# A change to a kernel

A Trainium2 kernel in raw Bass. Each change is traced through the code before it is run; then its result is given, and at the end why.

## The inputs

From the reference program:

~~~python
D_MODEL = 2048
BATCH = 1
SEQ = 256
DEPTH = 1
GRID_W = 64
CTX_LEN = 256
HEAD_DIM = 128
NA_HEADS = 8
RET_HEADS = 8
NA_WIDTH = NA_HEADS * HEAD_DIM
RET_WIDTH = RET_HEADS * HEAD_DIM
MIX_WIDTH = NA_WIDTH + RET_WIDTH
WIN_ROWS = 8
WIN_COLS = 16
RET_CHUNK = 128
ROPE_BASE = 10000.0
N_EXPERTS = 16
EXPERT_FF = 1024
CAPACITY_FACTOR = 2
N_MOD = 6
EPS = 1e-6
NEG_INF = -1e30
KV_COLS = 2 * NA_WIDTH + 2 * RET_WIDTH
IN_COLS = KV_COLS + NA_WIDTH + 2 * RET_WIDTH
LAT_SPLITS = (NA_WIDTH, 2 * NA_WIDTH, 2 * NA_WIDTH + RET_WIDTH, KV_COLS, KV_COLS + NA_WIDTH, KV_COLS + NA_WIDTH + RET_WIDTH)
CTX_KV_SPLITS = (NA_WIDTH, 2 * NA_WIDTH, 2 * NA_WIDTH + RET_WIDTH)
CTX_Q_SPLITS = (NA_WIDTH, NA_WIDTH + RET_WIDTH)
kernel_name = 'hybrid_natten_retention_ecmoe_dit_block'
_drawn_inputs = setup_inputs
def setup_inputs(seed: int = 0) -> dict:
    key = jax.random.key(seed)
    ks = jax.random.split(key, 24)
    f32 = jnp.float32
    def nrm(k, shape, scale):
        return jax.random.normal(k, shape, f32) * scale
    gamma0 = 1.0 - 2.0 ** (-5.0 - jnp.arange(RET_HEADS, dtype=f32))
    decay_logit = jnp.log(gamma0) - jnp.log1p(-gamma0)
    return {
        'x': nrm(ks[0], (BATCH, SEQ, D_MODEL), 1.0),
        'c': nrm(ks[1], (BATCH, D_MODEL), 1.0),
        'ctx': nrm(ks[2], (BATCH, CTX_LEN, D_MODEL), 1.0),
        'c_ctx': nrm(ks[3], (D_MODEL,), 1.0),
        'w_mod': nrm(ks[4], (DEPTH, D_MODEL, N_MOD * D_MODEL), 0.5 * D_MODEL ** -0.5),
        'b_mod': nrm(ks[5], (DEPTH, N_MOD * D_MODEL), 0.02),
        'norm_mix_w': 1.0 + nrm(ks[6], (DEPTH, D_MODEL), 0.02),
        'norm_ffn_w': 1.0 + nrm(ks[7], (DEPTH, D_MODEL), 0.02),
        'w_in': nrm(ks[8], (DEPTH, D_MODEL, IN_COLS), D_MODEL ** -0.5),
        'na_rpb': nrm(ks[9], (DEPTH, NA_HEADS, 2 * WIN_ROWS - 1, 2 * WIN_COLS - 1), 0.1),
        'ret_decay_fwd': decay_logit[None] + nrm(ks[10], (DEPTH, RET_HEADS), 0.1),
        'ret_decay_bwd': decay_logit[None] + nrm(ks[11], (DEPTH, RET_HEADS), 0.1),
        'ret_gn_w': 1.0 + nrm(ks[12], (DEPTH, RET_WIDTH), 0.02),
        'w_out': nrm(ks[13], (DEPTH, MIX_WIDTH, D_MODEL), MIX_WIDTH ** -0.5),
        'w_router': nrm(ks[14], (DEPTH, D_MODEL, N_EXPERTS), D_MODEL ** -0.5),
        'w_gate': nrm(ks[15], (DEPTH, N_EXPERTS, D_MODEL, EXPERT_FF), D_MODEL ** -0.5),
        'w_up': nrm(ks[16], (DEPTH, N_EXPERTS, D_MODEL, EXPERT_FF), D_MODEL ** -0.5),
        'w_down': nrm(ks[17], (DEPTH, N_EXPERTS, EXPERT_FF, D_MODEL), EXPERT_FF ** -0.5),
        'final_norm_w': 1.0 + nrm(ks[18], (D_MODEL,), 0.02),
    }
def setup_inputs(seed=0):
    import zlib
    import numpy as np
    out = dict(_drawn_inputs(seed))
    spreads = {}
    factors = {'b_mod': 3.121,
     'norm_mix_w': 8.0,
     'norm_ffn_w': 8.0,
     'na_rpb': 25.631,
     'ret_gn_w': 8.0,
     'final_norm_w': 8.061}
    for name, (base, spread) in spreads.items():
        noise = np.random.default_rng([zlib.crc32(name.encode()), seed]).standard_normal(out[name].shape)
        drawn = base * np.exp(spread * noise) if base else spread * noise
        out[name] = __import__('jax').numpy.asarray(drawn.astype(out[name].dtype))
    for name, factor in factors.items():
        out[name] = (out[name] * factor).astype(out[name].dtype)
    return out
~~~

## The kernel

This version passes the check below. Parts that the changes do not touch are left out, as marked.

~~~python
from contextlib import ExitStack
import concourse.bass as bass
import numpy as np
from concourse import mybir
F32 = mybir.dt.float32
F32R = mybir.dt.float32r
BF16 = mybir.dt.bfloat16
ALU = mybir.AluOpType
ACT = mybir.ActivationFunctionType
AX_X = mybir.AxisListType.X
P = 128
D = 2048
KC = D // P
# ... lines 14 to 24 left out
BLOCKS = [(kind, g) for fam in (("kn", "qn", "vn"), ("kr", "qr", "vr", "gr")) for g in range(2) for kind in fam]
NB = len(BLOCKS)
NO = D // 512
MOD_BEFORE = 8
# ... lines 29 to 33 left out
MOD_AT = {step: (MOD_BEFORE + n // KC, n % KC) for n, step in enumerate(MOD_STEPS)}
# ... lines 35 to 44 left out
RET_BLOCKS = {9: 0, 13: 1}
# ... lines 46 to 65 left out
def sums_by(b, k):
    return MOD_BEFORE + sum(1 for step in MOD_SUMS if step <= (b, k))
def stream_items():
    items = []
    for i in range(MOD_BEFORE):
# ... lines 71 to 74 left out
    for b in range(PAIRED, NB + NO):
# ... lines 76 to 82 left out
def busy_until(item):
    kind, b, q = item
    if kind == "mod" and b < MOD_BEFORE:
        return 4 * b - (5 if q < 2 else 3)
    if kind == "mod":
        b, k = MOD_STEPS[KC * (b - MOD_BEFORE) + 2 * q + 1]
# ... lines 89 to 125 left out
def build(nc, x, x_cols, cond, w_mod_a, w_mod_b, b_row, w_in, rpb, w_out,
# ... lines 127 to 157 left out
    part = at("part", 156, [2, 512])
# ... lines 159 to 178 left out
    mrow = at("mrow", 186, [2, 512])
# ... lines 180 to 213 left out
    stack = small[:, 160:192]
    sel = small[:, 192:194]
    bcol = small[:, 194:258].rearrange("p (m k) -> p m k", m=4)
    nmc = small[:, 258:274]
    nfc = small[:, 274:290]
    gnc = small[:, 290:298]
    decs = small[:, 298:314]
    cosT = small[:, 314:570].rearrange("p (t d) -> p t d", t=2)
    sinT = small[:, 570:826].rearrange("p (t d) -> p t d", t=2)
    wr = small[:, 826:1082].rearrange("p (k e) -> p k e", k=KC)
    stat = at("stat", 172, [4, 512])
    rstd_b, diag = pb[:, 0, :], pb[:, 1, :]
    wrb = rt[:, 256:512].rearrange("p (k e) -> p k e", k=KC)
    shift_sum, shift_lg = rt[:, 212:228], rt[:, 228:244]
    aff = rt[:, 0:32].rearrange("p (t e) -> p t e", t=2)
    rmax, rsum = rt[:, 32:34], rt[:, 34:36]
    gts = rt[:, 36:68].rearrange("p (t e) -> p t e", t=2)
    sels = rt[:, 68:100].rearrange("p (t e) -> p t e", t=2)
    slotm = rt[:, 100:132].rearrange("p (t e) -> p t e", t=2)
    top8 = rt[:, 132:164]
    eq_b = rt[:, 164:180].bitcast(BF16).rearrange("p (t e) -> p t e", t=2)
    gt_b = rt[:, 180:196].bitcast(BF16).rearrange("p (t e) -> p t e", t=2)
    sel_b = rt[:, 196:212].bitcast(BF16).rearrange("p (t e) -> p t e", t=2)
    bank = [es.enter_context(nc.psum_tensor(f"bank{i}", [P, 512], F32)) for i in range(8)]
    def sem(name):
        return es.enter_context(nc.semaphore(name))
    consts_in = sem("consts_in")
    rows_in = sem("rows_in")
    cond_in = sem("cond_in")
    decay_in = sem("decay_in")
    late_in = sem("late_in")
    fw_in, fw_kept = sem("fw_in"), sem("fw_kept")
    extra_full = sem("extra_full")
    bias_in = sem("bias_in")
    tok_in = [sem(f"tok_in{t}") for t in range(4)]
    ring_full = [sem(f"ring_full{i}") for i in range(12)]
    spare_full = sem("spare_full")
    early_full = sem("early_full")
    half_full = [sem("half_full_a"), sem("half_full_b")]
    acc_zero = sem("acc_zero")
    h_in = sem("h_in")
    out_done = sem("out_done")
    act_link, dve_link, pool_link = sem("act_link"), sem("dve_link"), sem("pool_link")
    squares, folded, token_sq = sem("squares"), sem("folded"), sem("token_sq")
    mean_sq, rstd_ok, diag_ok, rstd_pe, normed = sem("mean_sq"), sem("rstd_ok"), sem("diag_ok"), sem("rstd_pe"), sem("normed")
    rstd_kept = sem("rstd_kept")
    pool_init, c_act = sem("pool_init"), sem("c_act")
    mod_item_used, part_act, part_dve = sem("mod_item_used"), sem("part_act"), sem("part_dve")
    mod_mac = sem("mod_mac")
    mod_small, mod_add, a_ready = sem("mod_small"), sem("mod_add"), sem("a_ready")
    lg_act, lg_dve = sem("lg_act"), sem("lg_dve")
    u_aff, uh_ok, ul_ok = sem("u_aff"), sem("uh_ok"), sem("ul_ok")
    hi_split, lo_split, chunk_used, tile_done = sem("hi_split"), sem("lo_split"), sem("chunk_used"), sem("tile_done")
    ev_act, ev_dve, roped = sem("ev_act"), sem("ev_dve"), sem("roped")
    kq_turned, kq_act, kq_dve = sem("kq_turned"), sem("kq_act"), sem("kq_dve")
    na_score, na_biased, na_exp, na_norm = sem("na_score"), sem("na_biased"), sem("na_exp"), sem("na_norm")
    na_turned, na_pt, na_out, na_mix = sem("na_turned"), sem("na_pt"), sem("na_out"), sem("na_mix")
    powers, masks = sem("powers"), sem("masks")
    ret_score, ret_masked, ret_out, ret_kept = sem("ret_score"), sem("ret_masked"), sem("ret_out"), sem("ret_kept")
    gate_act, ret_var, ret_rstd, ret_gated = sem("gate_act"), sem("ret_var"), sem("ret_rstd"), sem("ret_gated")
# ... lines 274 to 280 stand in the diff
    lg_pe, lg_copied = sem("lg_pe"), sem("lg_copied")
    og_ok, og_pe, tg_ok = sem("og_ok"), sem("og_pe"), sem("tg_ok")
    down_begun = sem("down_begun")
    moe_used, gathered, xg_dve = sem("moe_used"), sem("gathered"), sem("xg_dve")
    gu_act, gu_dve, summed, silu_ok, hid_ok = sem("gu_act"), sem("gu_dve"), sem("summed"), sem("silu_ok"), sem("hid_ok")
    g_pe, g_ok, y_ok, comb, comb_add = sem("g_pe"), sem("g_ok"), sem("y_ok"), sem("comb"), sem("comb_add")
    f_pre, f_out_a = sem("f_pre"), sem("f_out_a")
    gate_sum = sem("gate_sum")
    f_sq_a, f_mean, f_rstd, f_out = sem("f_sq_a"), sem("f_mean"), sem("f_rstd"), sem("f_out")
    items = stream_items()
    n_items = len(items)
    item_at = {it: n for n, it in enumerate(items)}
    slot, fill, fills, free_at = [], [], [0] * 12, [-99] * 12
    for n, item in enumerate(items):
        kind, b, q = item
        usable = [0, 1, 2, 3]
        if n < item_at["w", PAIRED, 0]:
            usable += [4, 5]
        if n < item_at["w", 2, 2]:
            usable += [6, 10, 11]
        if n < item_at["w", 3, 0]:
            usable.append(7)
        s_ = min(usable, key=lambda i: free_at[i])
        free_at[s_] = busy_until(item)
        fills[s_] += 16
        slot.append(s_)
        fill.append(fills[s_])
    def wait_item(eng, item):
        n = item_at[item]
        eng.wait_ge(ring_full[slot[n]], fill[n])
    n_even = [sum((tiles_of(i) + 1) // 2 for i in range(b)) for b in range(NB + 1)]
    def wait_evacuated(eng, b, t):
        if b >= NB:
            eng.wait_ge(h_ready, 2 * (b - NB) + t + 1)
        else:
            eng.wait_ge(ev_dve if t % 2 else ev_act, n_even[b] + t // 2 + 1)
    last_user = {}
    before = {}
    for b in range(NB + NO):
        for t in range(tiles_of(b)):
            before[b, t] = last_user.get(bank_of(b, t)) if b != 1 else None
            last_user[bank_of(b, t)] = (b, t)
    n_tile = [sum(tiles_of(i) - 1 for i in range(b)) for b in range(NB + NO + 1)]
    def wait_projected(eng, b, t):
        if t == tiles_of(b) - 1 or b == 1:
            eng.wait_ge(chunk_used, place(b, KC - 1) + 1)
        else:
            eng.wait_ge(tile_done, n_tile[b] + t + 1)
    kq_blocks = [b for b in range(NB) if BLOCKS[b][0] in ("kr", "qr")]
    n_kq = {b: sum(tiles_of(i) for i in kq_blocks if i < b) for b in kq_blocks}
    n_kk = {b: sum(tiles_of(i) for i in kq_blocks if i < b and BLOCKS[i][0][0] == "k") for b in kq_blocks}
    n_qq = {b: n_kq[b] - n_kk[b] for b in kq_blocks}
    ROPED = 2 * sum(1 for i in kq_blocks if BLOCKS[i][0][1] == "r")
    n_rope = {b: 2 * sum(1 for i in kq_blocks if i < b and BLOCKS[i][0][1] == "r") for b in kq_blocks}
    def wait_turned_read(eng, m):
        for b in kq_blocks:
            if n_kq[b] <= m < n_kq[b] + tiles_of(b):
                if BLOCKS[b][0][0] == "k":
                    eng.wait_ge(kq_dve, n_kk[b] + m - n_kq[b] + 1)
                else:
                    eng.wait_ge(kq_act, n_qq[b] + m - n_kq[b] + 1)
    moe_pairs = [2, 3] + sorted(range(2), key=lambda d: max(free_at[2 * d], free_at[2 * d + 1])) + [4, 5]
    RING = len(moe_pairs)
    def slot_buf(s):
        return ring[:, s, :] if s < 8 else (ring_b if s < 10 else ring_c)[:, s % 2, :]
    def ring_place(i):
        return i - (i > SPLIT) - (i > SPARE) - (i > EARLY) - (i > EXTRA)
    def moe_item(g, ei, i):
        first = isinstance(g, int) and g == ei == 0
        if first and i == EARLY:
            return early[:, :], early_full, 16
        if first and i == SPARE:
            return spare[:, :], spare_full, 16
        n = ring_place(i) if first else i - 4
        d = moe_pairs[n % RING]
        return pair_buf(d), ring_full[2 * d], g * (16 * 8) + (fills[2 * d] + 16 * (2 * ei + n // RING + 1))
    def moe_parts(g, ei, i):
        if isinstance(g, int) and g == ei == 0 and i == SPLIT:
            return [(halves[s].rearrange("p (k c) -> p k c", k=2), half_full[s], 16) for s in range(2)]
        buf, full, count = moe_item(g, ei, i)
        return [(buf.rearrange("p (k c) -> p k c", k=4), full, count)]
    def pair_buf(d):
        both = ring[:, 2 * d:2 * d + 2, :] if d < 4 else (ring_b if d == 4 else ring_c)[:, :, :]
        return both.rearrange("p s c -> p (s c)")
    last_bank = (bank[5], bank[7])
    def is_final(g, ei):
        return isinstance(g, int) and g == ei == 3
    def comb_bank(g, ei, cb, t):
        return (bank[cb] if t else bank[6]) if is_final(g, ei) else bank[6 + t]
    def combine_waits(g, ei):
        return ei < 3 and not (isinstance(g, int) and g == 3 and ei == 2)
    OUT_PIECES = ((1, 0, 512), (1, 512, 1280), (1, 1280, D), (0, 1024, D))
    def mod_acc(i):
        return (tmp[:, 0:2, :] if i == ASIDE else part[:, :, :]).rearrange("p a n -> p (a n)")
    x_v = x[0].rearrange("(t p) d -> t p d", p=P)
    out_v = out[0].rearrange("(t p) d -> t p d", p=P)
    block = es.enter_context(nc.Block())
    @block.sync
# ... lines 379 to 385 stand in the diff
                    sp.wait_ge(mod_item_used, 4 * b0 + q0 + 1)
                elif k0 == "mod":
                    sp.wait_ge(mod_mac, KC * (b0 - MOD_BEFORE) + 2 * q0 + 2)
                else:
                    sp.wait_ge(lo_split, place(b0, 4 * q0 + 3) + 1)
            if kind == "mod" and b < MOD_BEFORE:
                src = w_mod_a[b, q]
            elif kind == "mod":
                src = w_mod_b[b - MOD_BEFORE, q]
            else:
                src = w_in[b, q] if b < NB else w_out[b - NB, q]
            sp.dma_start(slot_buf(slot[n]), src).then_inc(ring_full[slot[n]], 16)
        def expert_item(e, i, at_):
            d = moe_pairs[at_ % RING]
            src = (w_gate, w_up, w_down)[i // 4][bass.ds(e, 1), i % 4]
            sp.dma_start(pair_buf(d), src.rearrange("a p n -> (a p) n")).then_inc(ring_full[2 * d], 16)
        def last_down_item(j):
            s = 2 * moe_pairs[(4 + j // 2) % RING] + j % 2
            sp.dma_start(slot_buf(s), w_down_last[j]).then_inc(ring_full[s], 16)
        sp.wait_ge(chunk_used, CHUNKS * NB)
        sp.dma_start(early[:, :], w_down[0, EARLY - 8]).then_inc(early_full, 16)
        sp.wait_ge(ret_out, 8)
        sp.wait_ge(ret_gated, 2)
        ring_items = [i for i in range(18) if i not in (SPLIT, SPARE, EARLY, EXTRA)]
        for i in ring_items[:RING]:
            d = moe_pairs[ring_place(i)]
            if i == 2:
                sp.wait_ge(masks, 8)
                sp.dma_start(extra_a[:, :, :].rearrange("p a n -> p (a n)"), w_down[0, EXTRA - 8][:, 0:2048]).then_inc(extra_full, 16)
                sp.wait_ge(roped, ROPED)
                sp.wait_ge(ret_mix_a, 4)
                sp.wait_ge(a_ready, MOD_BEFORE + 1)
                sp.dma_start(extra_b[:, :, :].rearrange("p a n -> p (a n)"), w_down[0, EXTRA - 8][:, 2048:3584]).then_inc(extra_full, 16)
            if d < 2:
                for s in (2 * d, 2 * d + 1):
                    _, b0, q0 = items[max(n for n in range(n_items) if slot[n] == s)]
                    sp.wait_ge(lo_split, place(b0, 4 * q0 + 3) + 1)
            if d == 4:
                sp.wait_ge(chunk_used, CHUNKS * (NB + NO))
                sp.dma_start(extra_c[:, :], w_down[0, EXTRA - 8][:, 3584:4096]).then_inc(extra_full, 16)
                for s in range(2):
                    sp.dma_start(halves[s][:, :], w_gate[0, SPLIT][:, 2048 * s:2048 * s + 2048]).then_inc(half_full[s], 16)
            if d == 5:
                sp.wait_ge(r_pe, 1)
            expert_item(0, i, ring_place(i))
        sp.wait_ge(h_sq, 2 * NO)
        sp.wait_ge(r_pe, 1)
        sp.dma_start(spare[:, :], w_up[0, SPARE - 4]).then_inc(spare_full, 16)
        for n in ring_items[RING:]:
            sp.wait_ge(moe_used, ring_items[ring_place(n) - RING] + 1)
            expert_item(n // 12, n % 12, ring_place(n))
        with sp.Fori(0, E - 2) as e:
            for n in range(18, 30):
                sp.wait_ge(moe_used, e * 12 + (n - RING + 1))
                if n in (20, 24, 28):
                    sp.sem_inc(down_begun, 1)
                expert_item(e + n // 12, n % 12, n - 4)
        for i in range(6, 8):
            sp.wait_ge(moe_used, 12 * (E - 1) + i - RING + 1)
            expert_item(E - 1, i, i - 4)
        for j in range(8):
            if j % 2 == 0:
                sp.wait_ge(moe_used, 12 * (E - 1) + 8 + j // 2 - RING + 1)
            last_down_item(j)
            if j == 1:
                sp.dma_start(mrow[0:P:32, 1, :], fw.rearrange("(q n) -> q n", q=4)).then_inc(fw_in, 16)
        for i, (t, c0, c1) in enumerate(OUT_PIECES):
            sp.wait_ge(f_out, i + 1)
            sp.dma_start(out_v[t][:, c0:c1], h2n[:, t, c0:c1]).then_inc(out_done, 16)
        sp.wait_ge(out_done, 16 * (len(OUT_PIECES) + 1))
    @block.tensor
    def _(pe):
        mm = nc.tensor.matmul
        def mod_item(i, q):
            if i >= 2 and q == 0:
                pe.wait_ge(mod_add, i - 1)
# ... lines 462 to 467 left out
        def mod_sums(i):
            if i < MOD_BEFORE:
# ... lines 470 to 472 left out
                for j in range(4):
                    last = mm(bank[6 + i % 2][:, 2 * j:2 * j + 2], part[:, i % 2, P * j:P * j + P], sel, start=True, stop=True)
            else:
                pe.wait_ge(mod_mac, KC * (i - MOD_BEFORE + 1))
                pe.wait_ge(mod_add, i)
# ... lines 478 to 485 left out
            last.then_inc(mod_small, 1)
        def project(b, k, tiles=None):
# ... lines 488 to 490 left out
            if b == NB:
                pe.wait_ge(ml_ok, k + 1)
# ... lines 493 to 515 left out
        def turn_tile(b, i):
# ... lines 517 to 522 left out
            pe.wait_ge(mod_add, sums_by(b + 1, 4 + i))
# ... lines 524 to 543 left out
        def na_values(g, u):
            hn = 4 * g + u // 2
            pe.wait_ge(na_pt, 8 * g + u + 1)
            if u == 1:
                wait_evacuated(pe, 3 * g + 2, 2)
                wait_evacuated(pe, 3 * g + 2, 3)
                pe.wait_ge(mod_add, sums_by(3 * g + 3, 8))
# ... lines 551 to 567 left out
        def ret_values(g, hh):
# ... lines 569 to 575 left out
            if hh == 1:
                pe.wait_ge(mod_add, sums_by(9 + 4 * g, 9))
# ... lines 578 to 582 left out
        def ret_turn(g):
            pe.wait_ge(ret_gated, g + 1)
            pe.wait_ge(mod_add, sums_by(10 + 4 * g, 8))
# ... lines 586 to 617 left out
        for i in range(1, MOD_BEFORE - 1):
# ... lines 619 to 627 left out
        for q in range(4):
            mod_item(MOD_BEFORE - 1, q)
        project(0, KC - 4)
        mod_sums(MOD_BEFORE - 1)
# ... lines 632 to 635 left out
        def turn_stream(cb):
# ... lines 637 to 639 left out
            for t in range(2):
                pe.wait_ge(h_ready, 2 * cb + (2 if cb == NO - 1 else t + 1))
                for i in range(4):
                    k = 4 * cb + i
                    bk = bank[(0 if cb == NO - 1 else 6) + i // 2]
# ... lines 645 to 647 left out
        def router_chunks(j):
            if j == 0:
                pe.wait_ge(a_ready, MOD_BEFORE + 1)
            pe.wait_ge(ht_act, j + 1)
            pe.wait_ge(ht_dve, j + 1)
            for quad in range(4):
                last = mm(bank[4][32 * quad:32 * quad + 32, 0:SEQ], wr_pad[:, 4 * j + quad, :], hTT[:, 4 * j + quad, :],
                          start=j == 0, stop=j == NO - 1)
            return last
        for b in range(PAIRED, NB + NO):
            for k in range(KC):
                if b < NB + NO - 1 or k < KC - LAST:
# ... lines 660 to 682 left out
                if b in RET_BLOCKS:
                    g = RET_BLOCKS[b]
# ... lines 685 to 688 left out
                if prev in RET_BLOCKS and k == 8:
                    ret_turn(RET_BLOCKS[prev])
# ... lines 691 to 696 left out
        for j in range(NO - 1):
            router_chunks(j)
        turn_stream(NO - 1)
        router_chunks(NO - 1).then_inc(lg_pe, 1)
# ... lines 701 to 737 left out
        def combine(g, ei, cb, tiles=(0, 1)):
# ... lines 739 to 873 left out
    def _(act):
# ... lines 875 to 895 left out
        def mod_part(i):
            act.wait_ge(mod_item_used, 4 * i + 4)
            if i >= 2:
                act.wait_ge(mod_small, i - 1)
            a(part[:, i % 2, :], bank[6 + i % 2][:, :], ACT.Copy).then_inc(part_act, 1)
# ... lines 901 to 908 left out
        def evacuate(b):
            kind = BLOCKS[b][0][0]
            for t in range(0, tiles_of(b), 2):
                wait_projected(act, b, t)
                if is_direct(b):
                    if b >= 3:
                        act.wait_ge(na_score, 8)
                    if kind == "k":
# ... lines 917 to 920 left out
                if kind in "kq":
# ... lines 922 to 924 left out
                    elif stage_of(b, t) < 2:
                        act.wait_ge(mod_small, ASIDE + 1)
                else:
                    dst = (vv if kind == "v" else gg)[:, t, :]
                    if kind == "g" and BLOCKS[b][1]:
                        act.wait_ge(ret_gated, 1)
                    if kind == "v" and b == 5:
                        act.wait_ge(na_out, 4)
                    if kind == "v" and b == 8:
                        act.wait_ge(na_out, 8)
                    if kind == "v" and b == 12:
# ... lines 936 to 954 left out
        def gamma_powers(n):
            if n:
                act.wait_ge(masks, n)
# ... lines 958 to 998 left out
        def keep_stream(cb):
            act.wait_ge(h_turned, cb + 1)
            if cb == 0:
                act.wait_ge(ml_ok, KC)
            a(hTT[:, 4 * cb:4 * cb + 2, :], bank[0 if cb == NO - 1 else 6][:, :].rearrange("p (k n) -> p k n", k=2),
# ... lines 1004 to 1006 left out
        for i in range(1, MOD_BEFORE):
            for n in range(4 * i - 3, 4 * i - (i == MOD_BEFORE - 1)):
                ahead(n)
            mod_part(i)
            for n in range(4 * i - (i == MOD_BEFORE - 1), 4 * i + 1):
# ... lines 1012 to 1014 left out
        for m in range(2):
            act.dma_start(mrow[0:P:32, m, :], b_row[m]).then_inc(rows_in, 16)
# ... lines 1017 to 1020 left out
        for b in range(PAIRED, NB + NO):
            prev = b - 1
            for k in range(KC):
                if k == 0 and 0 <= prev < NB:
                    evacuate(prev)
                    if prev in RET_BLOCKS:
                        ret_keep(RET_BLOCKS[prev], 3)
                if prev in RET_BLOCKS and k == 9:
                    ret_mixed(RET_BLOCKS[prev], 0)
                    ret_mixed(RET_BLOCKS[prev], 1)
                if b == NB - 1 and k >= MIX_FROM:
                    mix_upper(k - MIX_FROM)
                if CHUNKS * b + k + AHEAD < CHUNKS * (NB + NO):
# ... lines 1034 to 1051 left out
                if b + 1 in RET_BLOCKS and k == 12:
                    gamma_powers(4 * RET_BLOCKS[b + 1])
                if b in RET_BLOCKS:
                    g = RET_BLOCKS[b]
# ... lines 1056 to 1059 left out
                if b in RET_BLOCKS and k == 13:
                    a(psumm[:, 0:1], mhalf[:, 0:1], ACT.Silu)
                if prev in RET_BLOCKS and k in (1, 2):
# ... lines 1063 to 1074 left out
                if b > NB and k in (3, 4):
                    cb, t = b - 1 - NB, k - 3
                    act.wait_ge(h_ready, 2 * cb + t + 1)
                    a(tmp[:, t, :], h[:, t, 512 * cb:512 * cb + 512], ACT.Square,
                      accum_out=ss[:, 4 * t + cb:4 * t + cb + 1]).then_inc(h_sq, 1)
        for t in range(2):
            act.wait_ge(h_ready, 2 * NO - 1 + t)
            a(tmp[:, t, :], h[:, t, 1536:2048], ACT.Square, accum_out=ss[:, 4 * t + 3:4 * t + 4]).then_inc(h_sq, 1)
        keep_stream(NO - 1)
# ... lines 1084 to 1127 left out
    def _(dve):
# ... lines 1129 to 1158 left out
        def mod_finish(i):
            dve.wait_ge(mod_small, i + 1)
            m = (i - 4) // 2
            if i < MOD_BEFORE:
                for mi in range(2):
                    last = v.tensor_tensor(modc[:, mi, 2 * i:2 * i + 2, :],
                                           bank[6 + i % 2][:, 4 * mi:4 * mi + 4].rearrange("p (k c) -> p k c", c=2),
                                           bcol[:, mi, 2 * i:2 * i + 2].unsqueeze(2).broadcast_to([P, 2, 2]), ALU.add)
                last.then_inc(mod_add, 1)
            elif m in (2, 5):
                if i == MOD_BEFORE:
                    dve.wait_ge(rows_in, 32)
                for half in range(2):
                    r = 32 * (2 * (i % 2) + half)
                    last = v.tensor_tensor(mrow[r:r + 1, m // 3, :], mrow[r:r + 1, m // 3, :], bank[7][r:r + 1, :], ALU.add)
                last.then_inc(mod_add, 1)
            else:
                mi = m - 1
                k0 = 8 * (i % 2)
                v.tensor_tensor(modc[:, mi, k0:k0 + 8, :], bank[7][:, 0:16].rearrange("p (k c) -> p k c", c=2),
                                bcol[:, mi, k0:k0 + 8].unsqueeze(2).broadcast_to([P, 8, 2]), ALU.add).then_inc(mod_add, 1)
        def mod_multiply(i, k):
            if k == 0:
                dve.wait_ge(mod_small, i - 1 if i in (ASIDE, ASIDE + 1) else i)
# ... lines 1183 to 1189 left out
            else:
                dve.wait_ge(mod_mac, KC * (i - MOD_BEFORE) + k)
                ins = v.scalar_tensor_tensor(out=acc, in0=w, scalar=csT[:, k, 0:1], in1=acc, op0=ALU.mult, op1=ALU.add)
            ins.then_inc(mod_mac, 1)
        def norm_scale(i):
            dve.wait_ge(mod_add, i + 1)
# ... lines 1196 to 1207 left out
        def evacuate(b):
            kind = BLOCKS[b][0][0]
            for t in range(1, tiles_of(b), 2):
                wait_projected(dve, b, t)
                if is_direct(b):
                    if b >= 3:
                        dve.wait_ge(na_score, 8)
                    if kind == "k":
# ... lines 1216 to 1219 left out
                if kind in "kq":
# ... lines 1221 to 1223 left out
                    elif stage_of(b, t) < 2:
                        dve.wait_ge(mod_small, ASIDE + 1)
                else:
                    dst = (vv if kind == "v" else gg)[:, t, :]
                    if kind == "v" and b == 5:
                        dve.wait_ge(na_out, 4)
                    if kind == "v" and b == 8:
                        dve.wait_ge(na_out, 8)
                    if kind == "v" and b == 12:
# ... lines 1233 to 1251 left out
            link(v.tensor_reduce(prec[:, n % 4:n % 4 + 1], pb[:, u % 2, :], AX_X, ALU.max))
            v.tensor_scalar(nmax[:, n % 4:n % 4 + 1], prec[:, n % 4:n % 4 + 1], -1.0, None, ALU.mult).then_inc(na_biased, 1)
        def na_normal(g, u):
            n = 8 * g + u
            dve.wait_ge(na_exp, n + 1)
            link(v.reciprocal(prec[:, n % 4:n % 4 + 1], psumm[:, n % 4:n % 4 + 1]))
            v.tensor_scalar(pb[:, u % 2, :], pb[:, u % 2, :], prec[:, n % 4:n % 4 + 1], None, ALU.mult).then_inc(na_norm, 1)
        def ret_mask(g, hh):
            n = 4 * g + hh
            dve.wait_ge(ret_score, n + 1)
            dve.wait_ge(masks, n + 1)
            if n >= 2:
                dve.wait_ge(ret_out, n - 1)
            for kt in range(4):
                o = P * (1 - kt % 2)
                last = v.tensor_tensor(pT[:, hh % 2, kt, :], bank[4 + kt // 2][:, SEQ * (kt % 2):SEQ * (kt % 2) + SEQ],
                                       wmask[:, hh % 2, kt // 2, o:o + SEQ], ALU.mult)
            last.then_inc(ret_masked, 1)
        def head_moments(g, hh):
            n = 4 * g + hh
            dve.wait_ge(ret_kept, n + 1)
            for it in range(2):
                last = v.bn_stats(bst[:, 2 * hh + it, :], pb[:, it, P * hh:P * hh + P])
            last.then_inc(ret_stats, 1)
            dve.wait_ge(ret_stats, n + 1)
            for i in (2 * hh, 2 * hh + 1):
                last = v.bn_aggr(mv[:, i, :], bst[:, i, :])
            link(last)
            v.tensor_scalar(rg[:, 2 * hh:2 * hh + 2], mv[:, 2 * hh:2 * hh + 2, 1], EPS, None, ALU.add).then_inc(ret_var, 1)
        def head_normal(g, hh):
            dve.wait_ge(ret_rstd, 4 * g + hh + 1)
            for it in range(2):
                i = 2 * hh + it
                last = v.tensor_scalar(pb[:, it, P * hh:P * hh + P], pb[:, it, P * hh:P * hh + P], mv[:, i, 0:1],
                                       rg[:, i:i + 1], ALU.subtract, ALU.mult)
            last.then_inc(ret_normed, 1)
        def ret_gate(g):
            dve.wait_ge(gate_act, 2 * g + 2)
            dve.wait_ge(ret_normed, 4 * g + 4)
            v.tensor_tensor(pb[:, :, :], pb[:, :, :], gg[:, :, :], ALU.mult).then_inc(ret_gated, 1)
        def ret_mixed(g, half):
            dve.wait_ge(ret_turned, g + 1)
            dve.wait_ge(ret_mix_a, 2 * g + half + 1)
            hn = 9 + 4 * g + 2 * half
            v.tensor_scalar(mixT[:, hn, :], bank[6 + half][:, SEQ:512], gnc[:, hn - 8:hn - 7], None, ALU.mult).then_inc(ret_mix_d, 1)
        def router_weights():
            link(v.scalar_tensor_tensor(out=a2[:, :], in0=modc[:, 3, :, 0], scalar=1.0, in1=nfc[:, :], op0=ALU.add, op1=ALU.mult))
            link(v.tensor_tensor(wrb, wr[:, :, :], modc[:, 2, :, 0:1].broadcast_to([P, KC, E]), ALU.mult))
            v.tensor_reduce(shift_sum, wrb.rearrange("p k e -> p e k"), AX_X, ALU.add).then_inc(shift_in, 1)
            dve.wait_ge(masks, 8)
            link(v.memset(wr_pad[:, :, :], 0.0))
            link(v.tensor_tensor(wr_pad[:, :, 0:E], wr[:, :, :], a2[:, :].unsqueeze(2).broadcast_to([P, KC, E]), ALU.mult))
            dve.wait_ge(shift_pe, 1)
            v.tensor_copy(shift_lg, bank[6][:, 0:E])
            v.memset(ones_b[:, :], 1.0).then_inc(a_ready, 1)
        def keep_stream(cb):
            dve.wait_ge(h_turned, cb + 1)
            if cb == 0:
                dve.wait_ge(ml_ok, KC)
            src = bank[1 if cb == NO - 1 else 7][:, :].rearrange("p (k n) -> p k n", k=2)
# ... lines 1312 to 1318 stand in the diff
                wait_projected(dve, b, t)
                link(v.tensor_tensor(tmp[:, 2 + t, :], bank[bank_of(b, t)][:, :], part[:, cb % 2, :], ALU.mult))
                v.tensor_tensor(h[:, t, 512 * cb:512 * cb + 512], h[:, t, 512 * cb:512 * cb + 512], tmp[:, 2 + t, :],
                                ALU.add).then_inc(h_ready, 1)
        def ahead(cidx):
            b, k = step_at(cidx)
            if b == 0:
                dve.wait_ge(normed, k + 1)
                v.tensor_scalar(xnT[:, k, 0:SEQ], xnT[:, k, 0:SEQ], acol[:, 0, k:k + 1], modc[:, 0, k, 0:1],
                                ALU.mult, ALU.add).then_inc(u_aff, 1)
            split(b, k)
            if b == 0:
                dve.wait_ge(uh_ok, k + 1)
                v.tensor_tensor(ul[:, k, :], xnT[:, k, :], uh[:, k, :].bitcast(F32), ALU.subtract).then_inc(ul_ok, 1)
        normalize(0)
        normalize(1)
        mod_finish(0)
        norm_scale(0)
        ahead(0)
        normalize(2)
        normalize(3)
        for i in range(1, MOD_BEFORE):
            for n in range(4 * i - 3, 4 * i - (i == MOD_BEFORE - 1)):
                ahead(n)
            if 2 * i + 2 < KC:
                normalize(2 * i + 2)
                normalize(2 * i + 3)
            mod_finish(i)
            norm_scale(i)
            for n in range(4 * i - (i == MOD_BEFORE - 1), 4 * i + 1):
                ahead(n)
        ahead(CHUNKS * PAIRED - 3)
        ahead(CHUNKS * PAIRED - 2)
        ahead(CHUNKS * PAIRED - 1)
        ahead(CHUNKS * PAIRED)
        evacuate(0)
        ahead(CHUNKS * PAIRED + 1)
        for b in range(PAIRED, NB + NO):
            prev = b - 1
            for k in range(KC):
                if k == 0 and 0 <= prev < NB:
                    evacuate(prev)
                if prev in RET_BLOCKS and k == 9:
                    ret_mixed(RET_BLOCKS[prev], 0)
                    ret_mixed(RET_BLOCKS[prev], 1)
                if b in NA_BLOCKS:
                    g = NA_BLOCKS[b]
                    if 4 <= k < 12:
                        na_bias(g, k - 4)
                    if 5 <= k < 13:
                        na_normal(g, k - 5)
                if CHUNKS * b + k + AHEAD < CHUNKS * (NB + NO):
                    ahead(CHUNKS * b + k + AHEAD)
                if k == 2 and prev >= NB:
                    residual(prev - NB)
                if b == NB + 1 and k == 8:
                    router_weights()
                if b > NB and k == 5:
                    keep_stream(b - NB - 1)
                if (b, k) in MOD_FINISH:
# ... lines 1379 to 1385 left out
                if b in RET_BLOCKS:
                    g = RET_BLOCKS[b]
# ... lines 1388 to 1391 left out
                if prev in RET_BLOCKS:
                    g = RET_BLOCKS[prev]
# ... lines 1394 to 1401 left out
        residual(NO - 1)
        dve.wait_ge(h_sq, 2 * NO)
        link(v.tensor_reduce(rs[:, 2:4], ss[:, :].rearrange("p (t c) -> p t c", t=2), AX_X, ALU.add))
        v.tensor_scalar(rs[:, 4:6], rs[:, 2:4], 1.0 / D, EPS, ALU.mult, ALU.add).then_inc(mean_sq, 1)
        keep_stream(NO - 1)
# ... lines 1407 to 1417 left out
        v.tensor_tensor(aff[:, :, :], aff[:, :, :], rmax.unsqueeze(2).broadcast_to([P, 2, E]),
# ... lines 1419 to 1422 left out
        v.tensor_tensor(aff[:, :, :], aff[:, :, :], rmax.unsqueeze(2).broadcast_to([P, 2, E]), ALU.mult).then_inc(r_dve, 1)
# ... lines 1424 to 1448 left out
        def one_hot(e0, n):
            for t in range(2):
                last = v.tensor_tensor(oh[t][:, CAP * e0:CAP * (e0 + n)].rearrange("p (e s) -> p e s", e=n),
                                       slotm[:, t, e0:e0 + n].unsqueeze(2).broadcast_to([P, n, CAP]),
                                       slots.unsqueeze(1).broadcast_to([P, n, CAP]), ALU.is_equal)
            return last
        link(v.tensor_tensor(ohr[:, :, 0:P].rearrange("p t (e s) -> p t e s", e=4),
                             slotm[:, :, 0:4].unsqueeze(3).broadcast_to([P, 2, 4, CAP]),
                             slots.unsqueeze(1).unsqueeze(1).broadcast_to([P, 2, 4, CAP]), ALU.is_equal))
        v.tensor_tensor(ohr[:, :, 0:P], ohr[:, :, 0:P], rs[:, 0:2].unsqueeze(2).broadcast_to([P, 2, P]),
# ... lines 1459 to 1466 left out
        def scattered(g, ei, cb, into_acc=False, tiles=(0, 1)):
# ... lines 1468 to 1471 left out
        def down_rows(g, ei):
            dve.wait_ge(m5_kept, 4)
# ... lines 1474 to 1490 left out
        def tokens_of(g):
# ... lines 1492 to 1497 left out
            for t in range(2):
                last = v.tensor_tensor(oha[:, t, :].rearrange("p (e s) -> p e s", e=4),
                                       oh[t][:, bass.ds(g * P, P)].rearrange("p (e s) -> p e s", e=4),
                                       aff[:, t, bass.ds(g * 4, 4)].unsqueeze(2).broadcast_to([P, 4, CAP]), ALU.mult)
# ... lines 1502 to 1545 left out
    @block.gpsimd
    def _(pool):
        gp = nc.gpsimd
        links = [0]
        def link(ins):
            links[0] += 1
            ins.then_inc(pool_link, 1)
            pool.wait_ge(pool_link, links[0])
        gp.memset(csT[:, :, :], 0.0).then_inc(pool_init, 1)
        gp.memset(ones[:, :], 1.0).then_inc(pool_init, 1)
        gp.memset(mhalf[:, :], -0.5).then_inc(pool_init, 1)
        pool.wait_ge(pool_init, 3)
        pool.wait_ge(mean_sq, 1)
        gp.tensor_tensor(rs[:, 0:4], rs[:, 4:8], mhalf[:, 0:4], ALU.pow).then_inc(rstd_ok, 1)
        def rope(b, t):
            wait_evacuated(pool, b, t)
            if n_rope[b] + t:
                pool.wait_ge(roped, n_rope[b] + t)
            s = stage_of(b, t)
            tv = tmp[:, s, :].rearrange("p (h a f e) -> p h a f e", h=4, a=2, f=2)
            rv = ropet[:, :].rearrange("p (h a f e) -> p h a f e", h=4, a=2, f=2)
            sv = sinT[:, t, :].rearrange("p (a f e) -> p a f e", a=2, f=2)
            for f in range(2):
                swapped = gp.tensor_tensor(rv[:, :, :, f], tv[:, :, :, 1 - f],
                                           sv[:, :, f].unsqueeze(1).broadcast_to([P, 4, 2, 32]), ALU.mult)
            link(swapped)
            link(gp.tensor_tensor(tmp[:, s, :].rearrange("p (h d) -> p h d", h=4),
                                  tmp[:, s, :].rearrange("p (h d) -> p h d", h=4),
                                  cosT[:, t, :].unsqueeze(1).broadcast_to([P, 4, P]), ALU.mult))
            gp.tensor_tensor(tmp[:, s, :], tmp[:, s, :], ropet[:, :], ALU.add).then_inc(roped, 1)
        def mask(n):
            pool.wait_ge(powers, 2 * n + 2)
            if n:
                pool.wait_ge(masks, n)
            if n >= 2:
                pool.wait_ge(ret_masked, n - 1)
            if n == 0:
                pool.wait_ge(na_biased, 16)
                pool.wait_ge(decay_in, 16)
            link(gp.tensor_tensor(wmask[:, n % 2, 1, :], gfb[:, 0, 256:640], gfb[:, 1, 0:384], ALU.add))
            gp.tensor_tensor(gfb[:, 0, 0:384], gfb[:, 0, 0:384], decay[:, 1280:1664], ALU.mult)
            link(gp.tensor_tensor(gfb[:, 1, 256:640], gfb[:, 1, 256:640], decay[:, 1664:2048], ALU.mult))
            gp.tensor_tensor(wmask[:, n % 2, 0, :], gfb[:, 0, 0:384], gfb[:, 1, 256:640], ALU.add).then_inc(masks, 1)
        def row_on_all(dst, m, quad):
            return gp.partition_broadcast(dst, mrow[32 * quad:32 * quad + 1, m, :])
        def mix_lower(k):
            pool.wait_ge(mh_ok, k + 1)
            pool.wait_ge(chunk_used, CHUNKS * (NB - 1) + KC // 2 + k // 2 + 1)
            gp.tensor_tensor(ml[:, k, :], mixT[:, k, :], mh[:, k, :].bitcast(F32), ALU.subtract).then_inc(ml_ok, 1)
        def head_root(n):
            pool.wait_ge(ret_var, n + 1)
            cs = slice(2 * (n % 4), 2 * (n % 4) + 2)
            gp.tensor_tensor(rg[:, cs], rg[:, cs], mhalf[:, 0:2], ALU.pow).then_inc(ret_rstd, 1)
        for b in range(NB):
            if b in kq_blocks and BLOCKS[b][0][1] == "r":
                rope(b, 0)
                rope(b, 1)
            if b + 1 in RET_BLOCKS:
                mask(4 * RET_BLOCKS[b + 1])
# ... lines 1605 to 1617 stand in the diff
                        for k in ((0, 1), (2, 3, 4), (5,))[hh - 1]:
# ... lines 1619 to 1629 stand in the diff
        pool.wait_ge(moe_used, SPLIT + 1)
        for cb in range(4):
            row_on_all(m5[:, 512 * cb:512 * cb + 512], 1, cb).then_inc(m5_kept, 1)
            pool.wait_ge(m5_kept, cb + 1)
        pool.wait_ge(moe_used, EARLY + 1)
        gp.memset(acc[:, :, :], 0.0).then_inc(acc_zero, 1)
        pool.wait_ge(fw_in, 16)
        pool.wait_ge(acc_zero, 1)
        pool.wait_ge(moe_used, EXTRA + 1)
        for cb in range(4):
            row_on_all(fwb[:, 512 * cb:512 * cb + 512], 1, cb).then_inc(fw_kept, 1)
            pool.wait_ge(fw_kept, cb + 1)
        pool.wait_ge(fw_kept, 4)
        pool.wait_ge(gathered, 32)
        for i in range(6):
            cb, t = i // 2, i % 2
            pool.wait_ge(comb_add, E * 8 - 8 + i + 2)
            cs = slice(512 * cb, 512 * cb + 512)
            gp.tensor_tensor(h2n[:, t, cs], h[:, t, cs], fwb[:, cs], ALU.mult).then_inc(f_pre, 1)
        pool.wait_ge(f_mean, 1)
        gp.tensor_tensor(rs[:, 0:2], rs[:, 4:6], mhalf[:, 0:2], ALU.pow).then_inc(f_rstd, 1)
    es.close()
def kernel(**inputs):
    import concourse.bacc as bacc
    from concourse.bass_utils import run_bass_kernel_spmd
    def cols(a):
        a = np.asarray(a)
        return np.ascontiguousarray(a.reshape(-1, P).T)
    def tiles(a, lead):
        n, rows, width = a.shape
        a = a.reshape(n, rows // P, P, width).transpose(0, 2, 1, 3)
        return np.ascontiguousarray(a).reshape(*lead, P, 2048)
    def wide_items(w):
        w = np.asarray(w)[0]
        return w.reshape(E, 4, -1, P, w.shape[2]).transpose(0, 1, 3, 2, 4).reshape(E, 4, P, 4096)
    consts = host_constants()
    w_mod, w_in, w_out = (np.asarray(inputs[n])[0] for n in ("w_mod", "w_in", "w_out"))
    b_mod = np.asarray(inputs["b_mod"]).reshape(6, D)
    mine = lambda a, n: np.broadcast_to(np.asarray(a).reshape(1, n), (P, n))
    router = np.asarray(inputs["w_router"])[0].reshape(KC, P, E).transpose(1, 0, 2).reshape(P, KC * E)
    small = [consts["small"], cols(b_mod[0]), cols(b_mod[1]), cols(b_mod[3]), cols(b_mod[4]),
             cols(inputs["norm_mix_w"]), cols(inputs["norm_ffn_w"]), cols(inputs["ret_gn_w"]),
             mine(inputs["ret_decay_fwd"], 8), mine(inputs["ret_decay_bwd"], 8), consts["turn"], router]
    last_down = np.asarray(inputs["w_down"])[0, E - 1]
    tokens = np.concatenate([np.asarray(inputs["x"])[0], np.asarray(inputs["ctx"])[0]], 0)
    arrays = {
        "x": inputs["x"], "x_cols": tokens.T.reshape(4, 4, P, 512).transpose(0, 2, 1, 3).reshape(4, P, 2048),
        "cond": np.concatenate([cols(inputs["c"]), cols(inputs["c_ctx"])], 1),
        "w_mod_a": tiles(np.stack([np.concatenate([w_mod[512 * q:512 * q + 512, D * m + 256 * i:D * m + 256 * i + 256] for m in range(2)], 1)
                                   for i in range(MOD_BEFORE) for q in range(4)]), (MOD_BEFORE, 4)),
        "w_mod_b": tiles(np.stack([w_mod[256 * q:256 * q + 256, 1024 * i:1024 * i + 1024]
                                   for i in range(4, 12) for q in range(8)]), (8, 8)),
        "b_row": np.ascontiguousarray(b_mod[[2, 5]].reshape(2, 4, 512)),
        "w_in": tiles(np.stack([w_in[512 * q:512 * q + 512, COL[kind] + 512 * g:COL[kind] + 512 * g + 512]
                                for kind, g in BLOCKS for q in range(4)]), (NB, 4)),
        "rpb": window_bias(np.asarray(inputs["na_rpb"])[0]),
        "w_out": tiles(np.stack([w_out[512 * q:512 * q + 512, 512 * j:512 * j + 512] for j in range(NO) for q in range(4)]), (NO, 4)),
        "w_gate": wide_items(inputs["w_gate"]), "w_up": wide_items(inputs["w_up"]), "w_down": wide_items(inputs["w_down"]),
        "w_down_last": tiles(np.stack([last_down[512 * r:512 * r + 512, 512 * j:512 * j + 512]
# ... lines 1689 to 1693 left out
    for name, a in arrays.items():
        a = np.ascontiguousarray(a)
        feeds[f"in_{name}"] = a
        args.append(nc.dram_tensor(f"in_{name}", a.shape, mybir.dt.from_np(a.dtype), kind="ExternalInput").ap())
    args.append(nc.dram_tensor("out_0", (1, SEQ, D), F32, kind="ExternalOutput").ap())
# ... lines 1699 to 1701 left out
~~~

## The check

Each version is built for the chip and then run in the instruction-level simulator with its race detector on. The run must end, and the outputs must be finite and agree with the reference within bounds. A version can fail by a data race, a semaphore race, a deadlock, NaN or inf, wrong values, a read of memory that it has not written, or a refusal by the build. The simulator fills memory that was never written with NaN and refuses most reads of bytes that still belong to an earlier tile.

## Change 1, to the kernel above

~~~diff
--- before.py
+++ after.py
@@ -274,7 +274,8 @@
     ret_stats, ret_normed = sem("ret_stats"), sem("ret_normed")
     ret_turned, ret_mix_a, ret_mix_d = sem("ret_turned"), sem("ret_mix_a"), sem("ret_mix_d")
     mh_ok, ml_ok = sem("mh_ok"), sem("ml_ok")
-    row_kept, m5_kept, h_ready, h_sq = sem("row_kept"), sem("m5_kept"), sem("h_ready"), sem("h_sq")
+    row_in = [sem(f"row_in{n}") for n in range(2)]
+    m5_kept, h_ready, h_sq = sem("m5_kept"), sem("h_ready"), sem("h_sq")
     h_turned, ht_act, ht_dve = sem("h_turned"), sem("ht_act"), sem("ht_dve")
     shift_in, shift_pe = sem("shift_in"), sem("shift_pe")
     r_pe, r_dve, r_act = sem("r_pe"), sem("r_dve"), sem("r_act")
@@ -379,7 +380,17 @@
     def _(sp):
         for j in range(4):
             sp.dma_start(xnT[:, 4 * j:4 * j + 4, :].rearrange("p k t -> p (k t)"), x_cols[j]).then_inc(tok_in[j], 16)
+        def row_on_all(cb):
+            sp.dma_start(part[:, cb % 2, :], mrow[32 * cb:32 * cb + 1, 0, :].partition_broadcast(P)).then_inc(row_in[cb % 2], 16)
         for n, (kind, b, q) in enumerate(items):
+            if kind == "out" and (b, q) == (NB + 1, 2):
+                sp.wait_ge(mod_small, MOD_BEFORE + 8)
+                sp.wait_ge(mod_add, MOD_BEFORE + 8)
+                row_on_all(0)
+                row_on_all(1)
+            if kind == "out" and (b, q) in ((NB + 2, 3), (NB + 3, 2)):
+                sp.wait_ge(h_ready, 2 * (b - NB - 1))
+                row_on_all(b - NB)
             if fill[n] > 16:
                 k0, b0, q0 = items[max(i for i in range(n) if slot[i] == slot[n])]
                 if k0 == "mod" and b0 < MOD_BEFORE:
@@ -1312,7 +1323,7 @@
             v.tensor_copy(hTT[:, 4 * cb + 2:4 * cb + 4, :], src).then_inc(ht_dve, 1)
         def residual(cb):
             b = NB + cb
-            dve.wait_ge(row_kept, cb + 1)
+            dve.wait_ge(row_in[cb % 2], 16 * (cb // 2 + 1))
             if cb == 0:
                 dve.wait_ge(h_in, 32)
             for t in range(2):
@@ -1605,13 +1616,6 @@
             if b in RET_BLOCKS:
                 for hh in range(1, 4):
                     mask(4 * RET_BLOCKS[b] + hh)
-                if RET_BLOCKS[b]:
-                    pool.wait_ge(mod_small, MOD_BEFORE + 8)
-                    pool.wait_ge(mod_add, MOD_BEFORE + 8)
-                    pool.wait_ge(masks, 8)
-                    for cb in range(2):
-                        row_on_all(part[:, cb, :], 0, cb).then_inc(row_kept, 1)
-                        pool.wait_ge(row_kept, cb + 1)
                 for hh in range(4):
                     head_root(4 * RET_BLOCKS[b] + hh)
                     if RET_BLOCKS[b] and hh:
@@ -1619,11 +1623,6 @@
                             mix_lower(k)
         for k in range(6, KC):
             mix_lower(k)
-        pool.wait_ge(ml_ok, KC)
-        for cb in range(2, NO):
-            pool.wait_ge(h_ready, 2 * (cb - 1))
-            row_on_all(part[:, cb % 2, :], 0, cb).then_inc(row_kept, 1)
-            pool.wait_ge(row_kept, cb + 1)
         pool.wait_ge(mean_sq, 2)
         gp.tensor_tensor(rs[:, 0:2], rs[:, 4:6], mhalf[:, 0:2], ALU.pow).then_inc(rstd_ok, 1)
         pool.wait_ge(rstd_ok, 2)
~~~

### Trace

**Step 1. The diff, in order.**
- Hunk 1: `row_kept` goes; `row_in` becomes a list of two semaphores. Net one semaphore more.
- Hunk 2, sync queue: a new `row_on_all(cb)` issues a DMA from `mrow[32*cb, 0, :]` into `part[:, cb % 2, :]`, adding 16 to `row_in[cb % 2]`. Rows 0 and 1 go before item ("out", NB+1, 2), row 2 before (NB+2, 3), row 3 before (NB+3, 2).
- Hunk 3, VectorE: `residual(cb)` waits on `row_in[cb % 2]` at `16 * (cb // 2 + 1)`.
- Hunk 4, GpSimd: rows 0 and 1 are removed, with waits on `mod_small`, `mod_add` and `masks` 8.
- Hunk 5, GpSimd: rows 2 and 3 are removed, with waits on `ml_ok` KC and `h_ready`.

**Step 2. Names and constants.** `row_kept` had one wait, in `residual`, which is replaced. The pool's own `row_on_all(dst, m, quad)` stays for `m5` and `fwb`; the new one is local to the sync function, so neither shadows the other. BLOCKS has 2·3 + 2·4 = 14 entries, so NB = 14 and NO = 4. The `ahead` calls run up to 28 and then continue at `CHUNKS * PAIRED - 3`, so that constant is 29, giving CHUNKS·PAIRED = 32. With CHUNKS = 16, PAIRED is 2; the call before the loop ends at 33, so AHEAD is 2.

**Step 3. Do the insertion points fire?** The test is `kind == "out"`. The body of `stream_items` is left out. The printed lines name "mod" and "w", and the source choice `w_in[b, q] if b < NB else w_out[b - NB, q]` works whether the w_out items are called "w" or "out". If no item were called "out", no row would be sent and `residual(0)` would wait for ever. The printed lines do not settle this; it remains a risk.

**Step 4. Is the DMA legal?** The destination is `part[:, cb % 2, :]`, 128 partitions by 512 fp32. The source is one SBUF partition repeated 128 times. The Trainium skill's DMA page says a source may repeat and only a destination must name each element once. Dtypes agree, so the hardware queue does no cast. Partition starts 0, 32, 64 and 96 are fine. Each destination row is 2 KiB, so descriptors are few. Whether `.partition_broadcast(P)` on a `[1, 512]` slice yields a shape that matches the destination is builder behaviour that is not printed; a size-1 dim left in the middle is the possible mismatch.

**Step 5. Is `mrow` ready before rows 0 and 1?** The bias comes by DMA on `rows_in`; VectorE waits for 32 at `i == MOD_BEFORE`, then adds in place with `mod_add`. For i = 8, m = 2, so rows 0 and 32 of plane 0; for i = 9, rows 64 and 96. All 16 `mod_finish` calls add one to `mod_add`, so `sp.wait_ge(mod_add, MOD_BEFORE + 8)` = 16 covers both planes. The DMA is issued by the waiting queue, so it starts after the completed adds.

**Step 6. Is `part` free for rows 0 and 1?** Its earlier users are ACT in `mod_part`, the VectorE accumulator in `mod_acc`, and TensorE's reads in `mod_sums`. TensorE waits for `mod_mac`, and its last read increments `mod_small`. The wait for 16 therefore follows every accumulator write and read. The new DMA is later than both.

**Step 7. Reuse of `part` for rows 2 and 3.** At b = 16 the wait is `2 * (16 - 14 - 1)` = 2, the end of `residual(0)`. Its two multiplies read `part[:, 0, :]` and are each linked before the add that increments `h_ready`. Row 2 writes plane 0 afterwards. At b = 17 the wait is 4, the end of `residual(1)`; row 3 writes plane 1. No overwrite is early.

**Step 8. Semaphore counts.** `row_in[0]`: row 0 gives 16, row 2 gives 32; `residual(0)` waits for 16, `residual(2)` for 32. `row_in[1]` serves rows 1 and 3 likewise. The DMA page warns that two DMAs in flight on one semaphore can fill each other's count. Here row 2 is issued only after `h_ready` 2, and that follows VectorE's wait for 16; row 3 follows `h_ready` 4. At most one DMA per semaphore is in flight.

**Step 9. Can the sync queue block itself?** Items up to (15, 1) are issued before the first wait. The `mod` sums must finish without item (15, 2). In the version before the change the pool waited for them before `head_root(4)`, which `ret_gated` 2 needs and TensorE's `ret_turn(1)` needs at (14, 8). So they finish on items of block 14 at latest. For the wait at (16, 3): `residual(0)` runs on VectorE at (15, 2), after `ahead` for chunk 4 of block 15, item (15, 1). All are issued, as is row 0. For (17, 2): `residual(1)` runs at (16, 2), needing item (16, 1) and row 1. `residual(2)` at (17, 2) needs item (17, 1) and row 2; `residual(3)` follows the loop with row 3 issued. No cycle is found, given step 3.

**Step 10. Removed `masks` 8.** The next pool writes are `rg` in `head_root` and `ml` in `mix_lower`. Could `ml` lie over the mask buffers while mask 7 still runs? `mix_lower` waits for `chunk_used` at 16·13 + 8 + k//2 + 1, a chunk-by-chunk release, which suggests that its bytes are split-activation chunks in use during block 13. The layout lines are left out. Later pool writes, apart from `rs` behind `mean_sq` 2, come after `moe_used`; VectorE's `ret_mask(7)` waits for masks 8 and TensorE uses its result, so that order survives.

**Step 11. Removed `ml_ok`, `mod_add` and `h_ready` on the pool.** The next printed instruction waits for `mean_sq` 2 and writes only `rs`; VectorE raises that after all residuals. The later `m5` broadcasts read plane 1 of `mrow`, once guarded by the pool's `mod_add` wait. They now follow `moe_used`, from TensorE, which itself waited for `h_ready` from VectorE instructions later than every `mod_finish`. That also closes. The pool's `h` reads follow `comb_add`. `ml` consumers wait through `ml_ok` themselves.

**Step 12. Weighing.** No certain fault is met in the printed lines. The riskiest new access is the DMA rewriting `part` plane 0 for row 2, closed by `sp.wait_ge(h_ready, 2 * (b - NB - 1))`. The open points are the hidden item name, which would give a deadlock, and the broadcast shape, which would give a refusal. Neither is shown to fail, so a pass is the forecast.

Verdict before the run: it passes the check (chance of passing: 75 in 100).

### Result

The version deadlocked.

~~~text
DeadlockException: Deadlock detected!
simulate(): machine quiescent with 49 timeline(s) still parked — deadlock:
  core 0 I-10329: parked on SemWait { wait: SyncWait { sync_type: semaphore, id: 138, ant_name: Some("mean_sq"), wait_mode: sem_ge_imm, wait_value: Some(2), wait_reg: None }, receive_overhead_ns: 35 }
  core 0 I-4137: parked on SemWait { wait: SyncWait { sync_type: semaphore, id: 196, ant_name: Some("h_ready"), wait_mode: sem_ge_imm, wait_value: Some(1), wait_reg: None }, receive_overhead_ns: 29 }
~~~

## Trying a fix

Step 3 found it. `h_ready` 1 comes from `residual(0)`, so the parked waits for `h_ready` 1 and `mean_sq` 2 fit absent rows: likely no item is called "out". The test must choose weight items under either name, excluding the ("mod", 15, 2) item.

~~~diff
--- before.py
+++ after.py
@@ -384,10 +384,10 @@
             sp.dma_start(part[:, cb % 2, :], mrow[32 * cb:32 * cb + 1, 0, :].partition_broadcast(P)).then_inc(row_in[cb % 2], 16)
         for n, (kind, b, q) in enumerate(items):
-            if kind == "out" and (b, q) == (NB + 1, 2):
+            if kind != "mod" and (b, q) == (NB + 1, 2):
                 sp.wait_ge(mod_small, MOD_BEFORE + 8)
                 sp.wait_ge(mod_add, MOD_BEFORE + 8)
                 row_on_all(0)
                 row_on_all(1)
-            if kind == "out" and (b, q) in ((NB + 2, 3), (NB + 3, 2)):
+            if kind != "mod" and (b, q) in ((NB + 2, 3), (NB + 3, 2)):
                 sp.wait_ge(h_ready, 2 * (b - NB - 1))
                 row_on_all(b - NB)
~~~

Both tests now fire at the w_out items whatever their name, so `row_in[0]` and `row_in[1]` each reach 16 and 32, and `residual` can raise `h_ready`. The waits before each row keep `part` free, as steps 6 to 9 hold. The new risk is that `row_on_all` is built for the first time: `.partition_broadcast(P)` of a `[1, 512]` slice may give an extra dimension and be refused. That is the main doubt. Chance of passing: 66 in 100.

The patched version was refused by the build.

~~~text
AssertionError: AP partition dimension must have nonzero step
  line 1698, in kernel: build(nc, *args)
  line 379, in build: @block.sync
  line 389, in _: row_on_all(0)
  line 384, in row_on_all: sp.dma_start(part[:, cb % 2, :], mrow[32 * cb:32 * cb + 1, 0, :].partition_broadcast(P)).then_inc(row_in[cb % 2], 16)
~~~

### A second try, on top of the first

The first fault is past the point of refusal: the changed test reached `row_on_all(0)`, so the name test was at fault, and it hid a second fault. `.partition_broadcast(P)` gives the source of `mrow` a partition step of 0, while the message asks an on-chip operand for "nonzero step" there. Step 4 took that view as legal. Every call of `row_on_all` shares the line. A repair that keeps the DMA has to fill 128 partitions of `part` from one row with ordinary partition steps. One copy to partition 0 and seven doublings of 1 to 64 partitions do it. Each doubling reads what earlier ones wrote, so the queue must wait for each full count. Eight DMAs add 128, so the wait in `residual` must ask for 128 and 256, not 16 and 32.

~~~diff
--- before.py
+++ after.py
@@ -382,5 +382,8 @@
             sp.dma_start(xnT[:, 4 * j:4 * j + 4, :].rearrange("p k t -> p (k t)"), x_cols[j]).then_inc(tok_in[j], 16)
         def row_on_all(cb):
-            sp.dma_start(part[:, cb % 2, :], mrow[32 * cb:32 * cb + 1, 0, :].partition_broadcast(P)).then_inc(row_in[cb % 2], 16)
+            sp.dma_start(part[0:1, cb % 2, :], mrow[32 * cb:32 * cb + 1, 0, :]).then_inc(row_in[cb % 2], 16)
+            for j in range(7):
+                sp.wait_ge(row_in[cb % 2], 128 * (cb // 2) + 16 * (j + 1))
+                sp.dma_start(part[2 ** j:2 ** (j + 1), cb % 2, :], part[0:2 ** j, cb % 2, :]).then_inc(row_in[cb % 2], 16)
         for n, (kind, b, q) in enumerate(items):
             if kind != "mod" and (b, q) == (NB + 1, 2):
@@ -1324,5 +1327,5 @@
         def residual(cb):
             b = NB + cb
-            dve.wait_ge(row_in[cb % 2], 16 * (cb // 2 + 1))
+            dve.wait_ge(row_in[cb % 2], 128 * (cb // 2 + 1))
             if cb == 0:
                 dve.wait_ge(h_in, 32)
~~~

All operands now have ordinary partition steps and equal shapes. Each copy waits for the one before, its halves are disjoint, and `1 + 1 + 2 + 4 + 8 + 16 + 32 + 64` fills 128 partitions. Rows 2 and 3 start at count 128, after `h_ready` shows that VectorE has passed its wait. The sync queue waits only on its own DMAs there, so no cycle is added. The removed `masks` wait of step 10 remains the main doubt. Chance of passing: 82 in 100.

The patched version passed the check.

The pass shows that rows delivered by eight chained DMAs suffice, and that no other fault shows; it was not run on a chip. The patch cures both faults and keeps the rows off GpSimd. It gives up most of the overlap of rows 0 and 1: only the last copy of row 0 can still be in flight when the first copy of row 1 is issued. The sync queue now waits inside each row before later items. The first try guessed at a left-out item name; the refusal bore it out. No run tested the removed `masks` wait alone.

## Why change 1 failed

Two rules decide the case. A wait whose increments stand behind a test that never matches does not end. The runs prove that the "out" tests never matched: the failing version built and ran, while the first call of `row_on_all` is refused by the build. Before the change the GpSimd code issued the row copies with no test on an item's kind. A chip would hang too; the Trainium skill's "Debugging Trainium Hangs" lists unsatisfiable waits as a cause.

The second rule comes from the build's assertion: the partition dimension of an on-chip operand needs a nonzero step, so a repeat over partitions cannot be written there, although a DMA source may otherwise repeat. Before the change `gp.partition_broadcast` did the spreading as a GpSimd instruction, whose operand `mrow[32 * quad:32 * quad + 1, m, :]` has an ordinary partition step.

The trace in hindsight. Step 3 asked the right question, named this very deadlock and then left it as a risk; step 12 forecast a pass over it, though a forecast of 75 in 100 needs "out" to be the name. The printed code leans the other way: the stream has one loop `for b in range(PAIRED, NB + NO):` for both kinds of block, the source `w_in[b, q] if b < NB else w_out[b - NB, q]` separates them by `b` and not by kind, and the printed literals elsewhere are "mod" and "w". The `append` itself is not printed, so this was strong evidence rather than proof.

Step 2 says that `row_kept` had one wait, in `residual`. It had others: the GpSimd code waited for `row_kept` at `cb + 1` after each row, in both removed loops. Those waits go with the diff, so this error did not cause the failure.

Step 4 doubted the broadcast's shape, but the refusal was for its partition step. A rule that a source may repeat does not say in which dimension the builder accepts a step of 0.

Steps 6 to 9 rest on the DMAs being issued, so they do not apply to the failing version. In the patched version the rows are issued, and the orders that steps 6, 7 and 9 find hold. Step 8's counts were replaced by 128 and 256; its point that one DMA at most is in flight per semaphore still holds, because the queue waits between the copies.

To carry over. When a change moves a semaphore's increments behind a test on a tag of a list, check that the list holds that tag, by every printed use of it; a guard that never matches leaves the moved wait without an increment, and it hides any fault in the code behind it, an operand that the build refuses included.
